# Multi-stage transformer with several attention types, modulated feed-forwards and a context stream

A Trainium2 kernel in Tile, and a series of changes to it. Each change is traced through the code, then its result is given.

The main activations stay in eight SBUF tiles `x0` to `x7`, and `emit` runs feed-forward, attention and pooling stages over them, each inside its own PSUM and SBUF pools. Weights stream in through `raw`, and `unit` splits each piece into a high and a low part in `whi` and `wlo`, so that `mm3` builds a product from three TensorE matmuls in one PSUM bank. VectorE and ScalarE evacuate the banks, apply gates and norms, and write the next stage's operands. Side work, first the modulation sums and later the context stream, waits in `self.extra` and is run by `tick` between the matmuls of the feed-forwards. Semaphores and slot releases are generated from tile accesses, so the order of first writes and the `bufs` of each tag decide what can proceed.

## The inputs

The reference program's inputs, by name, type and shape:

~~~text
x: float32 [1, 512, 1024]
ffn1_norm: float32 [2, 1024]
ffn1_w_gate: float32 [2, 1024, 2816]
ffn1_w_up: float32 [2, 1024, 2816]
ffn1_w_down: float32 [2, 2816, 1024]
ffn2_norm: float32 [2, 1024]
ffn2_w_gate: float32 [2, 1024, 2816]
ffn2_w_up: float32 [2, 1024, 2816]
ffn2_w_down: float32 [2, 2816, 1024]
mix_norm: float32 [2, 1024]
ev_w_in: float32 [1, 1024, 2840]
ev_w_out: float32 [1, 1024, 1024]
nsa_cmp_pos_k: float32 [1, 32, 64]
nsa_cmp_pos_v: float32 [1, 32, 64]
nsa_cmp_k_w1: float32 [1, 2048, 128]
nsa_cmp_k_w2: float32 [1, 128, 64]
nsa_cmp_v_w1: float32 [1, 2048, 128]
nsa_cmp_v_w2: float32 [1, 128, 64]
mla_w_in: float32 [1, 1024, 416]
mla_q_norm: float32 [1, 256]
mla_kv_norm: float32 [1, 128]
mla_w_uq: float32 [1, 256, 1536]
mla_w_ukv: float32 [1, 128, 2048]
mla_w_out: float32 [1, 1024, 1024]
final_norm: float32 [1024]
c_2: float32 [1, 1024]
ctx_2: float32 [1, 256, 1024]
c_ctx_2: float32 [1024]
ada_w_2: float32 [2, 1024, 6144]
ada_b_2: float32 [2, 6144]
norm_w_2: float32 [2, 2, 1024]
pool_w_2: float32 [1, 4, 256, 256]
pool_b_2: float32 [1, 1024]
pool_scale_2: float32 [1, 1024]
attn_w_qkv_2: float32 [1, 1024, 1536]
attn_q_gain_2: float32 [1, 128]
attn_k_gain_2: float32 [1, 128]
attn_w_o_2: float32 [1, 1024, 1024]
ret_w_in_2: float32 [0, 1024, 6144]
ret_decay_logit_2: float32 [0, 2, 4]
ret_gn_w_2: float32 [0, 2048]
ret_w_out_2: float32 [0, 2048, 1024]
ffn_w_up_2: float32 [2, 1024, 5632]
ffn_conv_w_2: float32 [2, 3, 5632]
ffn_conv_b_2: float32 [2, 5632]
ffn_w_down_2: float32 [2, 2816, 1024]
~~~

## The kernel

This version passes the check below. Parts that the changes do not touch are left out, as marked.

~~~python
import math
from contextlib import ExitStack, contextmanager
import numpy as np
import concourse.bacc as bacc
import concourse.bass as bass
import concourse.tile as tile
from concourse import mybir
from concourse.bass_utils import run_bass_kernel_spmd
F32 = mybir.dt.float32
F32R = mybir.dt.float32r
BF = mybir.dt.bfloat16
I32 = mybir.dt.int32
AF = mybir.ActivationFunctionType
OP = mybir.AluOpType
AX = mybir.AxisListType
PSUM = bass.MemoryType.PSUM
D, S, C, FF = 1024, 512, 256, 2816
KD = D // 128
KF = FF // 128
NB = S // 128
EPS = 1e-6
NEG = -1e30
PARTS = ((0, 8), (8, 16), (16, 22))
EV_GROUPS = (
# ... lines 25 to 31 left out
EV_W = tuple(sum(n for _, n in g) for g in EV_GROUPS)
def _rope_np(theta, pos, dims):
    inv = (np.float32(theta) ** (-np.arange(0, dims, 2, dtype=np.float32) / np.float32(dims))).astype(np.float32)
    ang = pos.astype(np.float32)[:, None] * inv[None, :]
    return np.cos(ang).astype(np.float32), np.sin(ang).astype(np.float32)
def _by_block(t):
    return np.ascontiguousarray(t.reshape(NB, 128, -1).transpose(1, 0, 2))
def constants():
    f = np.float32
    c = {}
    p = np.arange(128)
    c["ident"] = np.eye(128, dtype=f)
    c["causal"] = np.where(p[None, :] <= p[:, None], 0.0, NEG).astype(f)
    d = p[:, None] + 384 - np.arange(512)[None, :]
    cnt = ((d >= 0) & (d <= 128)).astype(int) + ((d >= 0) & (d % 4 == 0)) + ((d >= 0) & (d % 16 == 0))
    c["dil"] = np.where(cnt > 0, np.log(np.maximum(cnt, 1)) * 8.0, NEG).astype(f)
    t = np.arange(S)
    n = np.arange(32)
    ok = (16 * n[None, :] + 31 <= t[:, None]) & (n[None, :] < 31)
    c["cmpneg"] = _by_block(np.where(ok, 0.0, NEG).astype(f))
    c["cmpone"] = _by_block(ok.astype(f))
    co, si = _rope_np(500000.0, t, 16)
    c["ropep"] = _by_block(np.concatenate([co, co, -si, si], 1))
    co, si = _rope_np(500000.0, t, 32)
    c["ropem"] = _by_block(np.concatenate([co, co, -si, si], 1))
    cr, sr = _rope_np(10000.0, t // 64, 64)
    cc, sc = _rope_np(10000.0, t % 64, 64)
    c["ropea"] = _by_block(np.concatenate([cr, cr, cc, cc, -sr, sr, -sc, sc], 1))
    band = np.zeros((4, 3, 128, 144), f)
    for g, w in enumerate((2, 4, 8, 16)):
        lo, hi = np.clip(t - w // 2, 0, S), np.clip(t + w // 2, 0, S)
        full = ((t[:, None] >= lo[None, :]) & (t[:, None] < hi[None, :])) / (hi - lo)[None, :].astype(f) - np.eye(S)
        for v, b in enumerate((0, 1, 3)):
            a, z = max(0, 128 * b - 8), min(S, 128 * b + 136)
            band[g, v, :, :z - a] = full[128 * b:128 * b + 128, a:z]
    c["band"] = np.ascontiguousarray(band.transpose(2, 0, 1, 3)).reshape(128, 12 * 144)
    edge = np.ones((4, 2, 8), f)
    for g, w in enumerate((2, 4, 8, 16)):
        for e in range(8):
            if e < w // 2:
# ... lines 72 to 77 left out
def _cols(v):
    return np.asarray(v).reshape(-1, 128).T
COLS = {}
def _pack_cols(a):
    parts, at = [], 0
    for name, v in a:
        m = _cols(v)
        COLS[name] = (at, m.shape[1])
        at += m.shape[1]
        parts.append(m)
    return np.ascontiguousarray(np.concatenate(parts, 1))
def _ktiles(w):
    return w.reshape(w.shape[0] // 128, 128, w.shape[1])
def _up(wa, wb):
    k, n = wa.shape
    a = wa.reshape(KD, 128, n // 128, 128).transpose(2, 1, 0, 3)
    b = wb.reshape(KD, 128, n // 128, 128).transpose(2, 1, 0, 3)
    return np.ascontiguousarray(np.stack([a, b], 2)).reshape(n // 128, 128, 2048)
def _pairs(w, k0, k1):
    n = w.shape[1]
    t = w[k0 * 128:k1 * 128].reshape(k1 - k0, 128, n // 256, 2, 128).transpose(2, 1, 3, 0, 4)
    return np.ascontiguousarray(t).reshape(n // 256, 128, 2 * (k1 - k0) * 128)
def _down(w):
    out = np.zeros((12, 128, 2048), w.dtype)
    for i, (k0, k1) in enumerate(PARTS):
        out[4 * i:4 * i + 4, :, :2 * (k1 - k0) * 128] = _pairs(w, k0, k1)
    return out
# ... lines 105 to 113 left out
def pack(i):
# ... lines 115 to 154 left out
    aw = i["ada_w_2"].reshape(2, KD, 128, 24, 256).transpose(0, 3, 2, 1, 4)
    o["adaw"] = np.ascontiguousarray(aw).reshape(2, 24, 128, 2048)
    pk, pv = (i[f"nsa_cmp_pos_{n}"][0].reshape(16, 2, 64).transpose(1, 2, 0).reshape(128, 16) for n in "kv")
    cols = [("f1", i["ffn1_norm"]), ("f2", i["ffn2_norm"]), ("mix", i["mix_norm"]), ("fin", i["final_norm"]),
            ("nw", i["norm_w_2"]), ("pb", i["pool_b_2"]), ("psc", i["pool_scale_2"]), ("ab", i["ada_b_2"]),
            ("mq", i["mla_q_norm"]), ("mkv", i["mla_kv_norm"]),
            ("cw", i["ffn_conv_w_2"]), ("cb", i["ffn_conv_b_2"]), ("c", i["c_2"]), ("cc", i["c_ctx_2"]),
# ... lines 162 to 165 left out
class Net:
    def __init__(self, tc, aps, ctx):
        self.tc, self.nc, self.a, self.ctx = tc, tc.nc, aps, ctx
        nc = self.nc
        self.cst = ctx.enter_context(tc.tile_pool(name="cst", bufs=1))
        self.wp = ctx.enter_context(tc.tile_pool(name="wp", bufs=1))
        self.act = ctx.enter_context(tc.tile_pool(name="act", bufs=1))
        self.extra, self.later, self.ticks, self.every = [], [], 0, 2
        self.x = []
        for k in range(KD):
            t = self.cst.tile([128, S], F32, name=f"x{k}")
            nc.sync.dma_start(t, aps["xT"][:, k])
            self.x.append(t)
        self.cols = self.cst.tile([128, aps["cols"].shape[1]], F32, name="cols")
        nc.scalar.dma_start(self.cols, aps["cols"])
        self.ident = self.cst.tile([128, 128], F32, name="ident")
        nc.scalar.dma_start(self.ident, aps["ident"])
        self.identr = self.cst.tile([128, 128], F32R, name="identr")
        nc.vector.tensor_copy(self.identr, self.ident)
        self.identb = self.cst.tile([128, 128], BF, name="identb")
        nc.vector.tensor_copy(self.identb, self.ident)
        causal = self.act.tile([128, 128], F32, name="causal", tag="dg", bufs=2)
        nc.scalar.dma_start(causal, aps["causal"])
        self.maskb = self.cst.tile([128, 128], BF, name="maskb")
        nc.vector.tensor_copy(self.maskb, causal)
        self.ones = self.cst.tile([128, 128], F32, name="ones")
        nc.vector.memset(self.ones, 1.0)
        self.mean = self.cst.tile([128, 1], F32, name="mean")
        nc.vector.memset(self.mean, 1.0 / D)
    def col(self, name, i, n=1):
        at, w = COLS[name]
        assert i + n <= w
        return self.cols[:, at + i:at + i + n]
    @contextmanager
    def phase(self, name, **banks):
        with self.psum(name, **banks):
            with self.sbuf(name) as tp:
                yield tp
    @contextmanager
    def psum(self, name, **banks):
        with self.tc.tile_pool(name=name + "_ps", bufs=1, space=PSUM, reuse_waits="tile") as ps:
            self.ps, self.banks = ps, banks
            yield ps
    @contextmanager
    def sbuf(self, name):
        with self.tc.tile_pool(name=name + "_sb", bufs=1, reuse_waits="tile") as tp:
            self.tp = tp
            yield tp
    def bank(self, tag, name=None, dt=F32, n=512):
        return self.ps.tile([128, n], dt, name=name or tag, tag=tag, bufs=self.banks[tag])
    def tmp(self, tag, bufs, n=512, dt=F32, shape=None, name=None):
        return self.tp.tile(shape or [128, n], dt, name=name or tag, tag=tag, bufs=bufs)
    def raw(self, src, n=2048):
        t = self.wp.tile([128, 2048], F32, name="raw", tag="raw", bufs=2)
        self.nc.sync.dma_start(t[:, :n], src)
        return t
    def unit(self, src, n=2048, chunk=1024):
        nc = self.nc
        raw = self.raw(src, n)
        out = []
        for at in range(0, n, chunk):
            m = min(chunk, n - at)
            h = self.wp.tile([128, 1024], F32R, name="whi", tag="whi", bufs=3)
            l = self.wp.tile([128, 1024], F32R, name="wlo", tag="wlo", bufs=3)
            nc.scalar.copy(h[:, :m], raw[:, at:at + m])
            nc.vector.tensor_tensor(l[:, :m], raw[:, at:at + m], h[:, :m], op=OP.subtract)
            out.append((h, l))
        return out, chunk
    @staticmethod
    def blk(u, at, n=128):
        u, chunk = u
        h, l = u[at // chunk]
        at %= chunk
        assert at + n <= chunk
        return h[:, at:at + n], l[:, at:at + n]
    def mm3(self, ps, w, x, start, stop):
        mm = self.nc.tensor.matmul
        mm(ps, w[0], x[0], start=start, stop=False)
        mm(ps, w[0], x[1], start=False, stop=False)
        mm(ps, w[1], x[0], start=False, stop=stop)
    def split(self, h, l, src, scale=None):
        nc = self.nc
        if scale is None:
            nc.scalar.copy(h, src)
            nc.vector.tensor_tensor(l, src, h, op=OP.subtract)
        else:
            nc.scalar.activation(h, src, AF.Copy, scale=scale)
            nc.vector.scalar_tensor_tensor(l, src, scale, h, op0=OP.mult, op1=OP.subtract)
    def rsqrt(self, y, v, tmp):
        nc = self.nc
        nc.vector.tensor_scalar(tmp.bitcast(I32), v.bitcast(I32), 1, None, op0=OP.logical_shift_right)
        nc.vector.tensor_scalar(y.bitcast(I32), tmp.bitcast(I32), -1.0, float(0x5F3759DF), op0=OP.mult, op1=OP.add)
        for _ in range(3):
            nc.vector.tensor_tensor(tmp, y, y, op=OP.mult)
            nc.vector.scalar_tensor_tensor(tmp, tmp, -0.5, v, op0=OP.mult, op1=OP.mult)
            nc.vector.scalar_tensor_tensor(y, tmp, 1.5, y, op0=OP.add, op1=OP.mult)
    def pair(self, k):
        h = self.act.tile([128, S], F32R, name="xh", tag=f"xh{k}")
        l = self.act.tile([128, S], F32R, name="xl", tag=f"xl{k}")
        return h, l
    def squares(self, ss, k, src, scale=1.0):
# ... lines 267 to 269 left out
        else:
            q = self.act.tile([128, S], F32, name="sq", tag="sq", bufs=2)
# ... lines 272 to 274 left out
    def newss(self, n=S):
        t = self.act.tile([128, S], F32, name="ss", tag="ss", bufs=2)
        return t[:, :n]
    def scaled(self, g):
        xs, ss = [None] * KD, []
        def split(k):
            xs[k] = self.pair(k)
            self.split(*xs[k], self.x[k], g(k))
        def sq(k):
            if not ss:
                ss.append(self.newss())
            self.squares(ss[0], k, self.x[k])
        return (xs, ss), split, sq
    def meansq(self, ss, tag="ps", rows=D):
# ... lines 289 to 293 left out
        v = self.act.tile([128, 16], F32, name="rv", tag="rv", bufs=4)
        return ps[:, 0:n], v, n
    def rnorm(self, ss, tag="ps"):
        nc = self.nc
        ps, v, n = self.meansq(ss, tag)
        nc.vector.tensor_scalar(v[:, 0:n], ps, EPS, None, op0=OP.add)
        self.rsqrt(v[:, 4:4 + n], v[:, 0:n], v[:, 8:8 + n])
        return v[:, 4:4 + n]
    def roots(self, ss, ss2):
        nc = self.nc
        r1 = self.rnorm(ss)
        ps, v, n = self.meansq(ss2)
        nc.vector.tensor_tensor(v[:, 0:n], ps, r1, op=OP.mult)
        nc.vector.tensor_tensor(v[:, 0:n], v[:, 0:n], r1, op=OP.mult)
        nc.vector.tensor_scalar(v[:, 0:n], v[:, 0:n], EPS, None, op0=OP.add)
        self.rsqrt(v[:, 4:4 + n], v[:, 0:n], v[:, 8:8 + n])
        nc.vector.tensor_tensor(v[:, 12:12 + n], v[:, 4:4 + n], r1, op=OP.mult)
        return r1, v[:, 12:12 + n]
    def spread(self, r, tag="ps", name="R"):
        nc = self.nc
        n = r.shape[1]
        ps = self.bank(tag, "pR")
        for b in range(n):
            dg = self.act.tile([128, 128], F32, name="dg", tag="dg", bufs=2)
            nc.vector.tensor_scalar(dg, self.ident, r[:, b:b + 1], None, op0=OP.mult)
            nc.tensor.matmul(ps[:, b * 128:b * 128 + 128], self.ones, dg, start=True, stop=True)
        R = self.tmp(name, 1)
        nc.scalar.copy(R[:, :n * 128], ps[:, :n * 128])
        return R[:, :n * 128]
    def swiglu(self, f, op, after):
        nc = self.nc
        xs, ss = op
        with self.phase(f"ffn{f}", ps=8):
            R = None
            wait = []
            def evac(j, pg, pu):
                gt = self.tmp("gt", 3)
                nc.vector.tensor_tensor(gt, pg, R, op=OP.mult)
                nc.scalar.activation(gt, gt, AF.Silu)
                ut = self.tmp("ut", 3)
                nc.vector.tensor_tensor(ut, pu, R, op=OP.mult)
                nc.vector.tensor_tensor(ut, ut, gt, op=OP.mult)
                h = self.tmp("ah", 10, dt=F32R)
                l = self.tmp("al", 10, dt=F32R)
                self.split(h, l, ut)
                al.append((h, l))
            for i, (k0, k1) in enumerate(PARTS):
                al = []
                for j in range(k0, k1):
                    u = self.unit(self.a["up"][f, j])
                    pg, pu = self.bank("ps", "pg"), self.bank("ps", "pu")
                    for k in range(KD):
                        self.mm3(pg, self.blk(u, k * 128), xs[k], k == 0, k == KD - 1)
                    for k in range(KD):
                        self.mm3(pu, self.blk(u, 1024 + k * 128), xs[k], k == 0, k == KD - 1)
                    if j == 0:
                        r = self.rnorm(ss[0])
                        wait = [(j, pg, pu)]
                        continue
                    if j == 1:
                        R = self.spread(r)
                        evac(*wait[0])
                    evac(j, pg, pu)
                    self.tick()
                n = k1 - k0
                for m2 in range(4):
                    u = self.unit(self.a["down"][f, 4 * i + m2, :, :2 * n * 128], 2 * n * 128)
                    for mm in range(2):
                        m = 2 * m2 + mm
                        ps = self.bank("ps", "pd")
                        for k in range(n):
                            self.mm3(ps, self.blk(u, (mm * n + k) * 128), al[k], k == 0, k == n - 1)
                        nc.vector.scalar_tensor_tensor(self.x[m], ps, 0.5, self.x[m], op0=OP.mult, op1=OP.add)
                        if i == 2:
                            for fn in after:
                                fn(m)
                    self.tick()
            self.flush()
    def tick(self):
        self.ticks += 1
        if self.ticks % self.every == 0:
            self.flush()
            if self.extra:
                self.later = [fn() for fn in self.extra.pop(0)]
    def flush(self):
        for fn in self.later:
            if fn is not None:
                fn()
        self.later = []
    def residual(self, src, moving, after, late, gate=None):
        nc = self.nc
        for m2 in range(4):
            u = self.unit(src[m2])
            for mm in range(2):
                m = 2 * m2 + mm
                ps = self.bank("s", "pd")
                for k in range(KD):
                    self.mm3(ps, self.blk(u, (mm * KD + k) * 128), moving[k], k == 0, k == KD - 1)
                g = 1.0 if gate is None else gate(m)
                nc.vector.scalar_tensor_tensor(self.x[m], ps, g, self.x[m], op0=OP.mult, op1=OP.add)
                for fn in after:
                    fn(m)
        for fn in late:
            for m in range(KD):
                fn(m)
    def rope(self, view, half, tab):
        nc = self.nc
        h = view.shape[1]
        w = 2 * half
        t = self.tmp("ropet", 2, shape=[128, h, w], name="rt")
        u = self.tmp("ropeu", 2, shape=[128, h, w], name="ru")
        def tb(a, b):
            return tab[:, None, a:b].to_broadcast([128, h, b - a])
        nc.vector.tensor_tensor(t, view, tb(0, w), op=OP.mult)
        nc.vector.tensor_tensor(u[:, :, 0:half], view[:, :, half:w], tb(w, w + half), op=OP.mult)
        nc.vector.tensor_tensor(u[:, :, half:w], view[:, :, 0:half], tb(w + half, 2 * w), op=OP.mult)
        nc.vector.tensor_tensor(view, t, u, op=OP.add)
    def project(self, units, n, xs, evac, nb=NB, tag="s"):
        ps = {}
        for half in range(2):
# ... lines 414 to 473 left out
    def store(self, p):
        def done(bank):
            self.o[p] = self.pair(p)
            self.split(*self.o[p], bank)
        return done
# ... lines 479 to 488 left out
    def even(self, op, after, late):
# ... lines 490 to 492 left out
        SC = 0.125
        self.o = [None] * KD
        with self.phase("ev", s=4, t=2, o=2) as keep:
            rp = keep.tile([128, NB, 32], F32, name="rp")
            nc.scalar.dma_start(rp, a["ropep"])
            cneg = keep.tile([128, NB, 32], F32, name="cneg")
            nc.scalar.dma_start(cneg, a["cmpneg"])
            cone = keep.tile([128, NB, 32], F32, name="cone")
            nc.scalar.dma_start(cone, a["cmpone"])
            gates = keep.tile([128, NB, 24], F32, name="gates")
            VN = [keep.tile([128, 256], F32, name=f"vn{b}") for b in range(NB)]
            tq, tk, tv = [[keep.tile([128, 512], F32, name=f"t{n}{b}") for b in range(NB)] for n in "qkv"]
            kcT = keep.tile([128, 2, 32], F32, name="kcT")
            VB = keep.tile([128, 2, 2, 128], F32, name="VB")
            nc.vector.memset(VB, 0.0)
            QT = [keep.tile([128, 2, S], F32R, name="QT", tag="QT", bufs=4) for _ in range(4)]
            KT = [keep.tile([128, 2, 2, S], F32R, name="KT", tag="KT", bufs=2) for _ in range(2)]
# ... lines 510 to 512 left out
                def scale_into(dst, ps, b, n=512):
                    nc.scalar.activation(dst, ps[:, :n], AF.Copy, scale=r[:, b:b + 1])
# ... lines 515 to 522 left out
                def ev1(b, ps):
                    g1[b] = self.tmp("g1", 4)
                    scale_into(g1[b], ps, b)
                    v = g1[b].rearrange("p (h d) -> p h d", d=64)
                    self.rope(v[:, :, 0:16], 8, rp[:, b])
                def ev2(b, ps):
                    scale_into(VN[b], ps, b, 256)
                    nc.scalar.activation(gates[:, b], ps[:, 256:280], AF.Copy, scale=r[:, b:b + 1])
                def ev3(b, ps):
                    scale_into(tq[b], ps, b)
                    self.rope(tq[b].rearrange("p (h d) -> p h d", d=64)[:, :, 0:16], 8, rp[:, b])
                def ev4(b, ps):
                    scale_into(tk[b], ps, b)
                    self.rope(tk[b].rearrange("p (h d) -> p h d", d=64)[:, :, 0:16], 8, rp[:, b])
                def ev5(b, ps):
                    scale_into(tv[b], ps, b)
                def units(g):
                    n = EV_W[g]
                    return [a["evin"][2 * g + i, :, :4 * n] for i in range(2)]
# ... lines 542 to 622 left out
            with self.sbuf("ev_b") as tp:
                dl = self.act.tile([128, 512], F32, name="dl", tag="sq", bufs=2)
                nc.scalar.dma_start(dl, a["dil"])
                dmask = [tp.tile([128, 640], F32R, name=f"dm{i}") for i in range(2)]
# ... lines 627 to 630 left out
                def compressed(b):
# ... lines 632 to 650 left out
                    return sc
                def compressed_turn(b, sc):
                    t = self.bank("t", "ct")
                    for g in range(2):
                        nc.tensor.transpose(t[:, g * 128:g * 128 + 128],
                                            sc[:, 4 * g:4 * g + 4].rearrange("p h n -> p (h n)"), self.ident)
                    for g in range(2):
                        nc.scalar.copy(PTc[g][:, b * 128:b * 128 + 128], t[:, g * 128:g * 128 + 128])
# ... lines 659 to 665 left out
                def causal_qk(q, kh, kl):
                    def qk(s, i, n):
                        qb = q[:, i * 128:i * 128 + 128]
                        nc.tensor.matmul(s[:, :n], qb, kh[:, :n], start=True, stop=False)
                        nc.tensor.matmul(s[:, :n], qb, kl[:, :n], start=False, stop=False)
                        nc.tensor.matmul(s[:, i * 128:i * 128 + 128], self.identb, self.maskb, start=False, stop=True)
                    return qk
                def dil_qk(q, kh, kl):
                    def qk(s, i, n):
                        qb = q[:, i * 128:i * 128 + 128]
                        nc.tensor.matmul(s[:, :n], qb, kh[:, :n], start=True, stop=False)
                        nc.tensor.matmul(s[:, :n], qb, kl[:, :n], start=False, stop=False)
                        m = (3 - i) * 128
                        nc.tensor.matmul(s[:, :n], self.identr, dmask[0][:, m:m + n], start=False, stop=False)
                        nc.tensor.matmul(s[:, :n], self.identr, dmask[1][:, m:m + n], start=False, stop=True)
# ... lines 681 to 684 left out
                    def done(bank, p=p, g=g):
                        nc.tensor.matmul(bank, VB[:, g, p % 2], PTc[g], start=False, stop=True)
                        self.store(p)(bank)
# ... lines 688 to 696 left out
                def prep(p):
                    qt = keep.tile([128, 2, S], F32R, name="QT", tag="QT", bufs=4)
                    kt = keep.tile([128, 2, 2, S], F32R, name="KT", tag="KT", bufs=2)
# ... lines 700 to 725 left out
    def mla(self, op, after, late):
# ... lines 727 to 731 left out
        with self.phase("ml", s=4, t=2, o=2) as keep:
            rm = keep.tile([128, NB, 64], F32, name="rm")
            nc.scalar.dma_start(rm, a["ropem"])
            kr = keep.tile([128, NB, 2, 32], F32R, name="kr")
            cT = [[keep.tile([128, S], F32R, name=f"cT{c}{hl}") for hl in range(2)] for c in range(3)]
# ... lines 737 to 764 left out
            with self.sbuf("ml_b") as tp:
                tok, V, job = {}, {}, {}
                def at(c, b):
                    return tuple(x[:, b * 128:b * 128 + 128] for x in cT[c])
# ... lines 769 to 807 left out
                def qk(p, hh):
                    def fn(s, i, n):
                        big = job[p]
                        qb = slice(i * 128, i * 128 + 128)
                        mm = nc.tensor.matmul
                        mm(s[:, :n], big[:, 0, 0, hh, qb], big[:, 1, 0, hh, :n], start=True, stop=False)
                        mm(s[:, :n], big[:, 0, 1, hh, qb], big[:, 1, 0, hh, :n], start=False, stop=False)
                        mm(s[:, :n], big[:, 0, 0, hh, qb], big[:, 1, 1, hh, :n], start=False, stop=False)
                        mm(s[:, qb], self.identb, self.maskb, start=False, stop=True)
                    return fn
                units = []
                for p in range(8):
                    for i in range(NB):
                        for hh in range(2):
                            h4 = 2 * (p % 2) + hh
                            units.append(dict(
                                i=i, qk=qk(p, hh), gate=None,
                                v=lambda j, p=p, h4=h4: V[p // 2, j][:, 64 * h4:64 * h4 + 64],
                                first=True, last=True, done=self.store(p) if hh == 1 else None))
                prep(0)
                for p in range(1, 8):
                    units[8 * p - 8]["pre"] = lambda p=p: prep(p)
                self.units_attention(units, scale)
            self.residual(a["mlaout"], self.o, after, late)
    def silu_small(self, dst, src):
        nc = self.nc
        nc.scalar.activation(dst, src, AF.Silu)
    def ada_setup(self, pool):
        nc = self.nc
        self.sc = [self.cst.tile([128, KD], F32, name=f"silu{i}") for i in range(2)]
        for i, n in enumerate(("c", "cc")):
            nc.scalar.activation(self.sc[i], self.col(n, 0, KD), AF.Silu)
        self.mod = [self.cst.tile([128, 48], F32, name=f"mod{i}") for i in range(4)]
        accs = {}
        def gather(l, j):
            raw = self.tmp("adaw", 1, 2048)
            nc.sync.dma_start(raw, self.a["adaw"][l, j])
            for c in range(2):
                if l == 1 and c == 1 and j >= 8:
                    continue
                acc = accs[l, j, c] = self.tmp("adaacc", 3, 256)
                for k in range(KD):
                    w = raw[:, 256 * k:256 * k + 256]
                    s = self.sc[c][:, k:k + 1]
                    if k == 0:
                        nc.vector.tensor_scalar(acc, w, s, None, op0=OP.mult)
                    else:
                        nc.vector.scalar_tensor_tensor(acc, w, s, acc, op0=OP.mult, op1=OP.add)
        def total(l, j):
            ps = self.bank("ps", "pa")
            for c in range(2):
                if (l, j, c) not in accs:
                    continue
                acc = accs[l, j, c]
                for i in range(2):
                    nc.tensor.matmul(ps[:, 2 * c + i:2 * c + i + 1], acc[:, 128 * i:128 * i + 128],
                                     self.ones[:, 0:1], start=True, stop=True)
                nc.vector.tensor_tensor(self.mod[2 * l + c][:, 2 * j:2 * j + 2], ps[:, 2 * c:2 * c + 2],
                                        self.col("ab", 48 * l + 2 * j, 2), op=OP.add)
        def job(l, j):
            gather(l, j)
            return lambda: total(l, j)
        self.extra += [[lambda l=l, j=j: job(l, j)] for l in range(2) for j in range(24)]
    def mods(self, i, j):
        return lambda k: self.mod[i][:, 8 * j + k:8 * j + k + 1]
    def gain(self, name, l, j, i, extra=None):
        nc = self.nc
        t = self.cst.tile([128, KD], F32, name=name)
        nc.vector.scalar_tensor_tensor(t, self.mod[i][:, 8 * j:8 * j + 8], 1.0, self.col("nw", l * KD, KD),
                                       op0=OP.add, op1=OP.mult)
        if extra is not None:
            nc.vector.tensor_tensor(t, t, extra, op=OP.mult)
        return lambda k: t[:, k:k + 1]
    def modulate(self, dst, x, R, A, sh):
        nc = self.nc
# ... lines 883 to 885 left out
        nc.scalar.activation(dst[0], xr, AF.Identity, bias=sh, scale=A)
        nc.vector.tensor_scalar(xr, xr, A, sh, op0=OP.mult, op1=OP.add)
        nc.vector.tensor_tensor(dst[1], xr, dst[0], op=OP.subtract)
    def cpair(self, k):
        return [self.cp.tile([128, C], F32R, name=f"c{n}", tag=f"c{n}{k}") for n in "hl"]
# ... lines 891 to 923 left out
    def pool_gains(self, name, i):
        nc = self.nc
        t = self.cst.tile([128, 2, KD], F32, name=name)
        nc.vector.tensor_tensor(t[:, 0], self.mod[i][:, 16:24], self.col("psc", 0, KD), op=OP.mult)
        nc.vector.tensor_tensor(t[:, 1], t[:, 0], self.col("pb", 0, KD), op=OP.mult)
        return (lambda m: t[:, 0, m:m + 1]), (lambda m: t[:, 1, m:m + 1])
    def ssq(self, src):
        ss = []
        def sq(k):
            if not ss:
                n = src[k].shape[1]
                ss.append(self.newss() if n == S else self.cp.tile([128, n], F32, name="css", tag="css", bufs=2))
            self.squares(ss[0], k, src[k])
        return ss, sq
    def conv_ffn(self, l, streams, after):
        nc = self.nc
        with self.phase(f"cf{l}", ps=8):
            W = sum(st["n"] for st in streams)
            def conv(ps, n, m, dst):
                nc.scalar.activation(dst, ps[:, :n], AF.Identity, bias=self.col("cb", 44 * l + m),
                                     scale=self.col("cw", (3 * l + 1) * 44 + m))
                nc.vector.scalar_tensor_tensor(dst[:, 1:n], ps[:, 0:n - 1], self.col("cw", 3 * l * 44 + m),
                                               dst[:, 1:n], op0=OP.mult, op1=OP.add)
                nc.vector.scalar_tensor_tensor(dst[:, 0:n - 1], ps[:, 1:n], self.col("cw", (3 * l + 2) * 44 + m),
                                               dst[:, 0:n - 1], op0=OP.mult, op1=OP.add)
# ... lines 949 to 987 left out
    def context(self):
        nc = self.nc
        a = self.a
        self.cps = ExitStack()
        self.cp = cp = self.cps.enter_context(
            self.tc.tile_pool(name="second", bufs=1, reuse_waits="tile", side="right"))
        self.ctx_tiles = ctx = [cp.tile([128, C], F32, name=f"ctx{k}") for k in range(KD)]
        self.edge = cp.tile([128, 64], F32, name="edge")
        self.hc = hc = [None] * KD
        box = {}
        def load():
            for k in range(KD):
                nc.sync.dma_start(ctx[k], a["ctxT"][:, k])
            nc.sync.dma_start(self.edge, a["edge"])
            box["g1"] = self.gain("cg1", 0, 1, 1)
            box["g2"] = self.gain("cg2", 1, 4, 1)
            box["sg"] = self.pool_gains("csg", 1)
        def stats():
            cs, sq = self.ssq(ctx)
            for k in range(KD):
                sq(k)
            box["ss"] = cs[0]
        def root():
            box["r"] = self.rnorm(box["ss"])
        def wide():
            box["R"] = self.spread(box["r"], name="Rc")
            box["ops"] = []
        def operand(k):
            box["ops"].append(self.cpair(k))
            self.pool_operand(k, ctx[k], box["R"], box["g1"](k), self.mods(1, 0)(k), box["ops"][k])
        def mix():
            self.pool_out(box["ops"], C, *box["sg"], ctx, ())
        def mod(k):
            hc[k] = self.cpair(k)
            self.modulate(hc[k], ctx[k], box["R"], box["g2"](k), self.mods(1, 3)(k))
        def shift():
            w = self.raw(a["poolw"])
            ps = [self.bank("ps", "psh") for _ in range(2)]
            for g in range(4):
                for k in range(2):
                    nc.tensor.matmul(ps[g // 2][0:1, 256 * (g % 2):256 * (g % 2) + 256], self.mods(0, 0)(2 * g + k),
                                     w[:, (2 * g + k) * 256:(2 * g + k) * 256 + 256], start=k == 0, stop=k == 1)
            row = self.tmp("shrow", 1, 1024)
            for i in range(2):
                nc.scalar.copy(row[0:1, 512 * i:512 * i + 512], ps[i][0:1])
            box["row"] = row
        def shift2():
            self.shw = cp.tile([128, 1024], F32, name="shw")
            for i in range(2):
                ps = self.bank("ps", "psb")
                nc.tensor.matmul(ps, self.ones[0:1, :], box["row"][0:1, 512 * i:512 * i + 512], start=True, stop=True)
                nc.scalar.copy(self.shw[:, 512 * i:512 * i + 512], ps)
        self.extra = [[load], [stats], [root], [wide]]
        self.extra += [[lambda k=k: operand(k)] for k in range(KD)]
        self.extra += [[mix], [stats], [root], [wide]]
        self.extra += [[lambda k=k: mod(k), lambda k=k: mod(k + 1)] for k in range(0, KD, 2)]
        self.extra += [[shift], [shift2]]
    def second(self, op, fin):
        nc = self.nc
        a = self.a
        assert not self.extra
        if True:
            xa, ss1 = op
            ctx, hc = self.ctx_tiles, self.hc
            gf = self.col("fin", 0, KD)
            cg3 = self.gain("cg3", 2, 1, 3)
            x2 = self.gain("xg2", 1, 4, 0)
# ... lines 1055 to 1057 left out
            with self.phase("pool", ps=8) as tp:
                band = tp.tile([128, 12, 144], F32, name="band")
                nc.scalar.dma_start(band, a["band"].rearrange("p (v n) -> p v n", v=12))
                u = self.unit(a["poolw"])
                zt = [tp.tile([128, 1024], F32, name=f"z{b}") for b in range(NB)]
                r1 = None
                for half in range(2):
                    zp = [self.bank("ps", "pz") for _ in range(NB)]
                    for g in (2 * half, 2 * half + 1):
                        for b in range(NB):
                            for k in range(2):
                                x = tuple(t[:, b * 128:b * 128 + 128] for t in xa[2 * g + k])
                                self.mm3(zp[b][:, 256 * (g % 2):256 * (g % 2) + 256], x,
                                         self.blk(u, (2 * g + k) * 256, 256), k == 0, k == 1)
                    if half == 0:
                        for b in range(NB):
                            nc.scalar.copy(zt[b][:, 0:512], zp[b])
                r1, v = self.roots(ss1[0], fin[0])
                for half, z in ((0, zt), (1, zp)):
                    for b in range(NB):
                        nc.vector.scalar_tensor_tensor(zt[b][:, 512 * half:512 * half + 512], z[b][:, 0:512], v[:, b:b + 1],
                                                       self.shw[:, 512 * half:512 * half + 512],
                                                       op0=OP.mult, op1=OP.add)
                R1 = self.spread(r1, name="Rb")
                xs_, sq = self.ssq(self.x)
                y = []
                for m in range(KD):
                    t = self.tmp("xr", 2)
                    nc.vector.tensor_tensor(t, self.x[m], R1, op=OP.mult)
                    nc.scalar.activation(self.x[m], t, AF.Identity, bias=bsg(m), scale=gf[:, m:m + 1])
                    ps = self.bank("ps", "pp")
                    parts = [(b, 128 * b, 128 * b + 128) for b in range(NB)]
                    parts += [(b, 128 * b + 128, 128 * b + 136) for b in range(NB - 1)]
                    parts += [(b, 128 * b - 8, 128 * b) for b in range(1, NB)]
                    for i, (b, lo, hi) in enumerate(parts):
                        vr, o = 3 * (m // 2) + (0, 1, 1, 2)[b], max(0, 128 * b - 8)
                        nc.tensor.matmul(ps[:, lo:hi], zt[b][:, 128 * m:128 * m + 128], band[:, vr, lo - o:hi - o],
                                         start=i == 0, stop=i == len(parts) - 1)
                    nc.vector.scalar_tensor_tensor(self.x[m], ps, sg(m), self.x[m], op0=OP.mult, op1=OP.add)
                    sq(m)
                R = self.spread(self.rnorm(xs_[0]))
                hx = []
                for k in range(KD):
                    hx.append(self.pair(k))
                    self.modulate(hx[k], self.x[k], R, x2(k), self.mods(0, 3)(k))
            if self.stop == 7:
                return self.cps.close()
            cs, csq = self.ssq(ctx)
            xs_, xsq = self.ssq(self.x)
            self.conv_ffn(0, [dict(n=C, xs=hc, res=ctx, gate=self.mods(1, 5), after=(csq,)),
                              dict(n=S, xs=hx, res=self.x, gate=self.mods(0, 5), after=(xsq,))], ())
            if self.stop == 8:
                return self.cps.close()
            with self.phase("an", ps=8):
                R = self.spread(self.rnorm(cs[0]))
                hc = []
                for k in range(KD):
                    hc.append(self.cpair(k))
                    self.modulate(hc[k], ctx[k], R, cg3(k), self.mods(3, 0)(k))
                R = self.spread(self.rnorm(xs_[0]))
                hx = []
                for k in range(KD):
                    hx.append(self.pair(k))
                    self.modulate(hx[k], self.x[k], R, x3(k), self.mods(2, 0)(k))
            xs_, sq = self.ssq(self.x)
# ... lines 1123 to 1125 left out
            with self.phase("fn", ps=8):
                R = self.spread(self.rnorm(xs_[0]))
# ... lines 1128 to 1131 left out
            def out(m):
                nc.sync.dma_start(a["out_0_dram"][:, m], self.x[m])
# ... lines 1134 to 1163 left out
    def attend(self, hx, hc, after):
# ... lines 1165 to 1168 left out
        NK = S + C
        with self.sbuf("at") as keep, ExitStack() as self.ctx2:
            ra = keep.tile([128, NB, 256], F32, name="ra")
            nc.scalar.dma_start(ra, a["ropea"])
            gn = keep.tile([128, 256], F32, name="gn")
            nc.scalar.dma_start(gn, a["gains"].to_broadcast([128, 256]))
            KT = [keep.tile([128, 2, NK], F32R, name=f"KTa{i}") for i in range(2)]
            VT = [[keep.tile([128, 256], F32R, name=f"va{b}{i}") for i in range(2)] for b in range(6)]
            def turn(t, h, dst, col):
                hl = self.tmp("hl", 2, shape=[128, 2, 4, 128], dt=F32R)
                self.split(hl[:, 0, :h], hl[:, 1, :h], t.rearrange("p (h d) -> p h d", h=h))
# ... lines 1180 to 1185 left out
            with self.psum("ata", s=6, t=2):
                def evkv(b, ps):
                    kt[b] = keep.tile([128, 256], F32, name=f"kt{b}")
                    nc.scalar.copy(kt[b], ps[:, 0:256])
                    self.split(VT[b][0], VT[b][1], ps[:, 256:512])
# ... lines 1191 to 1204 left out
                qpool = self.ctx2.enter_context(self.tc.tile_pool(name="atq", bufs=1, reuse_waits="tile"))
                QT = [[qpool.tile([128, 4, S], F32R, name=f"QTa{g}{i}") for i in range(2)] for g in range(2)]
                with self.sbuf("ata"):
                    def postkv():
                        self.head_norm([kt[b] for b in range(6)], 2, gn[:, 128:256])
                        for b in range(6):
                            if b < NB:
                                self.axial(kt[b].rearrange("p (h d) -> p h d", h=2), ra[:, b])
                            turn(kt[b], 2, KT, 128 * b)
                    qt = {}
                    def evq(g):
                        def fn(b, ps):
                            qt[g, b] = self.tmp("qt", 5)
                            nc.scalar.copy(qt[g, b], ps)
                        return fn
                    def postq(g):
                        self.head_norm([qt[g, b] for b in range(NB)], 4, gn[:, 0:128])
                        for b in range(NB):
                            self.axial(qt[g, b].rearrange("p (h d) -> p h d", h=4), ra[:, b])
                            turn(qt[g, b], 4, QT[g], 128 * b)
# ... lines 1225 to 1281 left out
def emit(tc, aps, stop=None):
    with ExitStack() as ctx:
# ... lines 1284 to 1286 left out
        def norm(name, l):
            return lambda k: net.col(name, l * KD + k)
        op, f, q = net.scaled(norm("f1", 0))
        for k in range(KD):
            f(k)
            q(k)
        net.ada_setup(None)
        def steps(op):
            nxt, f, q = net.scaled(norm("mix", 0))
            yield net.swiglu(0, op, (f, q))
            op = nxt
            nxt, f, q = net.scaled(norm("f2", 0))
            yield net.even(op, (q,), (f,))
            op = nxt
            nxt, f, q = net.scaled(norm("f1", 1))
            yield net.swiglu(1, op, (f, q))
            op = nxt
            nxt, f, q = net.scaled(norm("mix", 1))
            yield net.swiglu(2, op, (f, q))
            op = nxt
            nxt, f, q = net.scaled(norm("f2", 1))
            yield net.mla(op, (q,), (f,))
            op = nxt
            net.context()
            net.every = 1
            gx = net.gain("xg1", 0, 1, 0, net.col("fin", 0, KD))
            nxt, f, q = net.scaled(gx)
            s2 = []
            def q2(k):
                if not s2:
                    s2.append(net.newss())
                net.squares(s2[0], k, net.x[k], net.col("fin", k))
            yield net.swiglu(3, op, (f, q, q2))
            yield net.second(nxt, s2)
        for i, _ in enumerate(steps(op)):
            if stop is not None and i + 1 >= min(stop, 7):
                break
        if stop is not None:
            for k in range(KD):
                nc.sync.dma_start(aps["out_0_dram"][:, k], net.x[k])
def kernel(**inputs):
    arrays = pack(inputs)
    nc = bacc.Bacc("TRN2", target_bir_lowering=False, num_devices=1)
    aps = {}
    for name, v in arrays.items():
        aps[name] = nc.dram_tensor(name, v.shape, mybir.dt.from_np(v.dtype), kind="ExternalInput").ap()
    aps["out_0_dram"] = nc.dram_tensor("out_0_dram", (128, KD, S), F32, kind="ExternalOutput").ap()
# ... lines 1334 to 1339 left out
~~~

## The check

Each version is built for the chip and then run in the instruction-level simulator with its race detector on. The run must end, and the outputs must be finite and agree with the reference within bounds. A version can fail by a data race (a PSUM bank conflict among them), a semaphore race, a deadlock, NaN or inf, wrong values, a read of memory that it has not written, or a refusal by the build. The simulator fills memory that was never written with NaN and refuses most reads of bytes that still belong to an earlier tile. Tile gives a tile its slot at its first write; tiles of one tag take their slots in the order in which the code first writes them, while other ready work may be reordered; a deadlock over slots is found when the kernel is built.

## Change 1, to the kernel above

~~~diff
--- before.py
+++ after.py
@@ -358,11 +358,14 @@
                 n = k1 - k0
                 for m2 in range(4):
                     u = self.unit(self.a["down"][f, 4 * i + m2, :, :2 * n * 128], 2 * n * 128)
-                    for mm in range(2):
+                    pd = [self.bank("ps", "pd") for _ in range(2)]
+                    steps = [(mm, k) for mm in range(2) for k in range(n)]
+                    if m2 == 0:
+                        steps.sort(key=lambda t: t[1] >= n - 2)
+                    for mm, k in steps:
+                        self.mm3(pd[mm], self.blk(u, (mm * n + k) * 128), al[k], k == 0, k == n - 1)
+                    for mm, ps in enumerate(pd):
                         m = 2 * m2 + mm
-                        ps = self.bank("ps", "pd")
-                        for k in range(n):
-                            self.mm3(ps, self.blk(u, (mm * n + k) * 128), al[k], k == 0, k == n - 1)
                         nc.vector.scalar_tensor_tensor(self.x[m], ps, 0.5, self.x[m], op0=OP.mult, op1=OP.add)
                         if i == 2:
                             for fn in after:
~~~

The change claims both `pd` banks of a down-projection pair before its matmuls and, for `m2 == 0`, moves the last two `k` steps of both banks to the end. Two things are to be checked: whether each `pd` bank still gets its `start` matmul first and its `stop` matmul last, and whether both chunks of the unit in `whi` and `wlo` stay held until the reordered matmuls have read them.

Each `pd` tile has 512 fp32 columns, one whole 2 KiB bank, so the two sums share no bank. For `m2 == 0` with `n` = 8 the key `t[1] >= n - 2` is false for `k` 0 to 5, and the sort is stable. Bank 0 runs `k` 0 to 5, bank 1 runs 0 to 5, then bank 0 runs 6 and 7 and bank 1 does the same. With `n` = 6 the cut falls after `k` = 3. Inside each bank `k` still rises from 0 to `n - 1`, so `start` is first, `stop` is last, and the `scalar_tensor_tensor` reads follow every step.

`unit` fills two of the three `whi` slots and two of the three `wlo` slots. For `n` = 8, bank 0 reads chunk 0 and bank 1 reads chunk 1. A tile is released after its last accessor, so chunk 0 stays until bank 0's `k` = 7, past bank 1's `k` = 5. The next unit takes the third slot and waits for chunk 0. No `m2 == 0` matmul needs that next unit, so they finish and the wait ends.

Verdict: it passes the check.

Result: the version passed the check.

## Change 2, to the kernel above

~~~diff
--- before.py
+++ after.py
@@ -1070,12 +1070,12 @@
                                 self.mm3(zp[b][:, 256 * (g % 2):256 * (g % 2) + 256], x,
                                          self.blk(u, (2 * g + k) * 256, 256), k == 0, k == 1)
                     if half == 0:
-                        for b in range(NB):
-                            nc.scalar.copy(zt[b][:, 0:512], zp[b])
+                        zp0 = zp
                 r1, v = self.roots(ss1[0], fin[0])
-                for half, z in ((0, zt), (1, zp)):
+                n = 0
+                for half, z in enumerate((zp0, zp)):
                     for b in range(NB):
-                        nc.vector.scalar_tensor_tensor(zt[b][:, 512 * half:512 * half + 512], z[b][:, 0:512], v[:, b:b + 1],
+                        nc.vector.scalar_tensor_tensor(zt[b][:, 512 * half:512 * half + 512], z[b], v[:, b:b + 1],
                                                        self.shw[:, 512 * half:512 * half + 512],
                                                        op0=OP.mult, op1=OP.add)
                 R1 = self.spread(r1, name="Rb")
@@ -1086,13 +1086,11 @@
                     nc.vector.tensor_tensor(t, self.x[m], R1, op=OP.mult)
                     nc.scalar.activation(self.x[m], t, AF.Identity, bias=bsg(m), scale=gf[:, m:m + 1])
                     ps = self.bank("ps", "pp")
-                    parts = [(b, 128 * b, 128 * b + 128) for b in range(NB)]
-                    parts += [(b, 128 * b + 128, 128 * b + 136) for b in range(NB - 1)]
-                    parts += [(b, 128 * b - 8, 128 * b) for b in range(1, NB)]
-                    for i, (b, lo, hi) in enumerate(parts):
-                        vr, o = 3 * (m // 2) + (0, 1, 1, 2)[b], max(0, 128 * b - 8)
-                        nc.tensor.matmul(ps[:, lo:hi], zt[b][:, 128 * m:128 * m + 128], band[:, vr, lo - o:hi - o],
-                                         start=i == 0, stop=i == len(parts) - 1)
+                    for b in range(NB):
+                        lo, hi = max(0, 128 * b - 8), min(S, 128 * b + 136)
+                        vr = (0, 1, 1, 2)[b]
+                        nc.tensor.matmul(ps[:, lo:hi], zt[b][:, 128 * m:128 * m + 128],
+                                         band[:, 3 * (m // 2) + vr, 0:hi - lo], start=b == 0, stop=b == NB - 1)
                     nc.vector.scalar_tensor_tensor(self.x[m], ps, sg(m), self.x[m], op0=OP.mult, op1=OP.add)
                     sq(m)
                 R = self.spread(self.rnorm(xs_[0]))
~~~

The change leaves the first half's sums in `zp0` instead of copying them to `zt`, and merges the pool's band matmuls into one per block over overlapping columns. Two things are to be checked: whether `roots` can get its `ps` banks while `zp0` and `zp` wait for `v`, and whether the overlapping `ps[:, lo:hi]` writes accumulate where columns are shared and overwrite elsewhere.

The phase is opened with `ps=8`. Each `half` makes `NB` = 4 `pz` tiles in tag `ps`, so the two halves first write eight tiles. With `zp0 = zp` nothing reads the first four before `roots`, and the only readers of all eight are the `scalar_tensor_tensor` lines, which need `v[:, b:b + 1]`.

`v` comes out of `self.roots(ss1[0], fin[0])`. Its first step is `rnorm`, whose `meansq` returns a `ps` slice from tag `ps`: a ninth tile, first written after the eight. It waits for a slot. A slot is released only when a `scalar_tensor_tensor` has read its `pz`; that instruction waits for `v`; `v` waits for the ninth tile. With eight of eight held, the circle is closed, and TensorE's later matmuls stand behind it.

On the chip the band writes are sound. The first, with `start`, covers columns 0 to 135; the next covers 120 to 263. By the Trainium skill's page "PSUM — Partial Sum Buffer", columns whose written bit is set accumulate and cleared ones are overwritten, so 120 to 135 add and 136 to 263 start afresh.

Verdict: it deadlocks.

Result: the version deadlocked.

~~~text
DeadlockException: Deadlock detected!
Tile raw_18441 (needed by I-18442, InstDMACopy from kernel.py::220) is waiting for a slot of tag 'raw' (without tag= or offset=, a tile's tag is its name) of pool 'wp' (bufs=2); all of that tag's slots are held by raw_18181, raw_18311.
Tile pr_17797 (needed by I-17798, InstMatmult from kernel.py::293) is waiting for a slot of tag 'ps' of pool 'pool_ps' (bufs=8); all of that tag's slots are held by pz_17693, pz_17694, pz_17695, pz_17696, pz_17745, pz_17746, pz_17747, pz_17748.
Tile whi_18187 (needed by I-18189, InstTensorCopy from kernel.py::230) is waiting for a slot of tag 'whi' (without tag= or offset=, a tile's tag is its name) of pool 'wp' (bufs=3); all of that tag's slots are held by whi_18053, whi_18057, whi_18183.
[cut]
~~~

## Change 3, to the kernel above

~~~diff
--- before.py
+++ after.py
@@ -42,6 +42,7 @@
     p = np.arange(128)
     c["ident"] = np.eye(128, dtype=f)
     c["causal"] = np.where(p[None, :] <= p[:, None], 0.0, NEG).astype(f)
+    c["sel"] = (p[:, None] % 32 == np.arange(32)[None, :]).astype(f)
     d = p[:, None] + 384 - np.arange(512)[None, :]
     cnt = ((d >= 0) & (d <= 128)).astype(int) + ((d >= 0) & (d % 4 == 0)) + ((d >= 0) & (d % 16 == 0))
     c["dil"] = np.where(cnt > 0, np.log(np.maximum(cnt, 1)) * 8.0, NEG).astype(f)
@@ -369,6 +370,7 @@
                                 fn(m)
                     self.tick()
             self.flush()
+            self.totals()
     def tick(self):
         self.ticks += 1
         if self.ticks % self.every == 0:
@@ -838,14 +840,16 @@
         for i, n in enumerate(("c", "cc")):
             nc.scalar.activation(self.sc[i], self.col(n, 0, KD), AF.Silu)
         self.mod = [self.cst.tile([128, 48], F32, name=f"mod{i}") for i in range(4)]
-        accs = {}
+        parts = {}
+        sel = self.cst.tile([128, 32], F32, name="sel")
+        nc.scalar.dma_start(sel, self.a["sel"])
         def gather(l, j):
             raw = self.tmp("adaw", 1, 2048)
             nc.sync.dma_start(raw, self.a["adaw"][l, j])
             for c in range(2):
                 if l == 1 and c == 1 and j >= 8:
                     continue
-                acc = accs[l, j, c] = self.tmp("adaacc", 3, 256)
+                acc = self.tmp("adaacc", 2, 256)
                 for k in range(KD):
                     w = raw[:, 256 * k:256 * k + 256]
                     s = self.sc[c][:, k:k + 1]
@@ -853,21 +857,27 @@
                         nc.vector.tensor_scalar(acc, w, s, None, op0=OP.mult)
                     else:
                         nc.vector.scalar_tensor_tensor(acc, w, s, acc, op0=OP.mult, op1=OP.add)
-        def total(l, j):
-            ps = self.bank("ps", "pa")
-            for c in range(2):
-                if (l, j, c) not in accs:
-                    continue
-                acc = accs[l, j, c]
-                for i in range(2):
-                    nc.tensor.matmul(ps[:, 2 * c + i:2 * c + i + 1], acc[:, 128 * i:128 * i + 128],
-                                     self.ones[:, 0:1], start=True, stop=True)
-                nc.vector.tensor_tensor(self.mod[2 * l + c][:, 2 * j:2 * j + 2], ps[:, 2 * c:2 * c + 2],
-                                        self.col("ab", 48 * l + 2 * j, 2), op=OP.add)
-        def job(l, j):
-            gather(l, j)
-            return lambda: total(l, j)
-        self.extra += [[lambda l=l, j=j: job(l, j)] for l in range(2) for j in range(24)]
+                t = self.tmp("adat", 1, 256)
+                nc.vector.transpose(t, acc)
+                if (l, c) not in parts:
+                    parts[l, c] = [self.tmp("adapart", 4, 192), j, j]
+                p = parts[l, c]
+                p[2] = j + 1
+                nc.vector.reduce_sum(p[0][:, 8 * j:8 * j + 8], t.rearrange("p (b j) -> p b j", j=32),
+                                     axis=AX.X)
+        def totals():
+            for (l, c), (p, j0, j1) in parts.items():
+                ps = self.bank("ps", "pa")
+                r = p.rearrange("p (c q) -> p q c", q=4)
+                lo, hi = 2 * j0, 2 * j1
+                for q in range(4):
+                    nc.tensor.matmul(ps[32 * q:32 * q + 32, lo:hi], sel, r[:, q, lo:hi], start=True, stop=True,
+                                     tile_position=(0, 32 * q))
+                nc.vector.tensor_tensor(self.mod[2 * l + c][:, lo:hi], ps[:, lo:hi],
+                                        self.col("ab", 48 * l + lo, hi - lo), op=OP.add)
+            parts.clear()
+        self.totals = totals
+        self.extra += [[lambda l=l, j=j: gather(l, j)] for l in range(2) for j in range(24)]
     def mods(self, i, j):
         return lambda k: self.mod[i][:, 8 * j + k:8 * j + k + 1]
     def gain(self, name, l, j, i, extra=None):
~~~

The change sums each modulation product by 32×32 transposes and `reduce_sum` into `adapart`, and finishes with `sel` matmuls in `totals` at each feed-forward's end. Two things are to be checked: whether block, quadrant and column indices carry every sum to its place in `mod`, and whether `totals` reads only `adapart` columns written in the same phase, before `mod` is used.

`nc.vector.transpose` turns each 32×32 block in place, as the Trainium skill's page "VectorE: DVE Perf Modes" describes. A value at row 32a+s, column 32b+r of `acc` moves to row 32a+r, column 32b+s. `reduce_sum` then leaves quadrant a's share of output 256j+32b+r in column 8j+b. `sel` adds the four quadrants. `r[:, q, c]` is column 4c+q, so q = b mod 4 and c = 2j + b // 4. The sum lands at row 32q+r, column c, which is output 128c+32q+r, the layout of `mod` and `ab`. Four `start=True` matmuls share a bank but write four different quadrants, and the skill's page "PSUM — Partial Sum Buffer" confines the clearing to the quadrants written.

A phase has 33 ticks, so the three phases can pop 16, 17 and 16 times, enough for 48 jobs. Jobs pop in order, so columns 8·`j0` to 8·`j1`−1 are all written in that phase, and `totals` reads exactly those. The second phase uses all four keys against `bufs` 4. The first printed reader of `mod`, `net.gain("xg1", ...)`, follows three `totals`.

Verdict: it passes the check.

Result: the version passed the check.

## Change 4, on top of change 3

~~~diff
--- before.py
+++ after.py
@@ -171,7 +171,7 @@
         self.cst = ctx.enter_context(tc.tile_pool(name="cst", bufs=1))
         self.wp = ctx.enter_context(tc.tile_pool(name="wp", bufs=1))
         self.act = ctx.enter_context(tc.tile_pool(name="act", bufs=1))
-        self.extra, self.later, self.ticks, self.every = [], [], 0, 2
+        self.extra, self.left = [], 0
         self.x = []
         for k in range(KD):
             t = self.cst.tile([128, S], F32, name=f"x{k}")
@@ -327,6 +327,7 @@
         with self.phase(f"ffn{f}", ps=8):
             R = None
             wait = []
+            self.left = KF + 8
             def evac(j, pg, pu):
                 gt = self.tmp("gt", 3)
                 nc.vector.tensor_tensor(gt, pg, R, op=OP.mult)
@@ -350,6 +351,7 @@
                     if j == 0:
                         r = self.rnorm(ss[0])
                         wait = [(j, pg, pu)]
+                        self.tick()
                         continue
                     if j == 1:
                         R = self.spread(r)
@@ -368,20 +370,16 @@
                         if i == 2:
                             for fn in after:
                                 fn(m)
-                    self.tick()
-            self.flush()
+                    if i < 2:
+                        self.tick()
             self.totals()
     def tick(self):
-        self.ticks += 1
-        if self.ticks % self.every == 0:
-            self.flush()
-            if self.extra:
-                self.later = [fn() for fn in self.extra.pop(0)]
-    def flush(self):
-        for fn in self.later:
-            if fn is not None:
+        self.left -= 1
+        if self.extra:
+            for fn in self.extra.pop(0)[1:]:
                 fn()
-        self.later = []
+        if self.extra and self.left and self.extra[0][0] is not None:
+            self.extra[0][0]()
     def residual(self, src, moving, after, late, gate=None):
         nc = self.nc
         for m2 in range(4):
@@ -843,28 +841,29 @@
         parts = {}
         sel = self.cst.tile([128, 32], F32, name="sel")
         nc.scalar.dma_start(sel, self.a["sel"])
-        def gather(l, j):
-            raw = self.tmp("adaw", 1, 2048)
-            nc.sync.dma_start(raw, self.a["adaw"][l, j])
-            for c in range(2):
-                if l == 1 and c == 1 and j >= 8:
-                    continue
-                acc = self.tmp("adaacc", 2, 256)
-                for k in range(KD):
-                    w = raw[:, 256 * k:256 * k + 256]
-                    s = self.sc[c][:, k:k + 1]
-                    if k == 0:
-                        nc.vector.tensor_scalar(acc, w, s, None, op0=OP.mult)
-                    else:
-                        nc.vector.scalar_tensor_tensor(acc, w, s, acc, op0=OP.mult, op1=OP.add)
-                t = self.tmp("adat", 1, 256)
-                nc.vector.transpose(t, acc)
-                if (l, c) not in parts:
-                    parts[l, c] = [self.tmp("adapart", 4, 192), j, j]
-                p = parts[l, c]
-                p[2] = j + 1
-                nc.vector.reduce_sum(p[0][:, 8 * j:8 * j + 8], t.rearrange("p (b j) -> p b j", j=32),
-                                     axis=AX.X)
+        raws = {}
+        def load(l, j):
+            raws[l, j] = self.tmp("adaw", 1, 2048)
+            nc.sync.dma_start(raws[l, j], self.a["adaw"][l, j])
+        def gather(l, j, c):
+            if (l, j) not in raws:
+                load(l, j)
+            raw = raws[l, j]
+            acc = self.tmp("adaacc", 2, 256)
+            for k in range(KD):
+                w = raw[:, 256 * k:256 * k + 256]
+                s = self.sc[c][:, k:k + 1]
+                if k == 0:
+                    nc.vector.tensor_scalar(acc, w, s, None, op0=OP.mult)
+                else:
+                    nc.vector.scalar_tensor_tensor(acc, w, s, acc, op0=OP.mult, op1=OP.add)
+            t = self.tmp("adat", 1, 256)
+            nc.vector.transpose(t, acc)
+            if (l, c) not in parts:
+                parts[l, c] = [self.tmp("adapart", 4, 192), j, j]
+            p = parts[l, c]
+            p[2] = j + 1
+            nc.vector.reduce_sum(p[0][:, 8 * j:8 * j + 8], t.rearrange("p (b j) -> p b j", j=32), axis=AX.X)
         def totals():
             for (l, c), (p, j0, j1) in parts.items():
                 ps = self.bank("ps", "pa")
@@ -877,7 +876,11 @@
                                         self.col("ab", 48 * l + lo, hi - lo), op=OP.add)
             parts.clear()
         self.totals = totals
-        self.extra += [[lambda l=l, j=j: gather(l, j)] for l in range(2) for j in range(24)]
+        for l in range(2):
+            for j in range(24):
+                self.extra.append((lambda l=l, j=j: load(l, j), lambda l=l, j=j: gather(l, j, 0)))
+                if l == 0 or j < 8:
+                    self.extra.append((None, lambda l=l, j=j: gather(l, j, 1)))
     def mods(self, i, j):
         return lambda k: self.mod[i][:, 8 * j + k:8 * j + k + 1]
     def gain(self, name, l, j, i, extra=None):
@@ -1047,11 +1050,11 @@
                 ps = self.bank("ps", "psb")
                 nc.tensor.matmul(ps, self.ones[0:1, :], box["row"][0:1, 512 * i:512 * i + 512], start=True, stop=True)
                 nc.scalar.copy(self.shw[:, 512 * i:512 * i + 512], ps)
-        self.extra = [[load], [stats], [root], [wide]]
-        self.extra += [[lambda k=k: operand(k)] for k in range(KD)]
-        self.extra += [[mix], [stats], [root], [wide]]
-        self.extra += [[lambda k=k: mod(k), lambda k=k: mod(k + 1)] for k in range(0, KD, 2)]
-        self.extra += [[shift], [shift2]]
+        self.extra = [(None, load), (None, stats), (None, root), (None, wide)]
+        self.extra += [(None, lambda k=k: operand(k)) for k in range(KD)]
+        self.extra += [(None, mix), (None, stats), (None, root), (None, wide)]
+        self.extra += [(None, lambda k=k: mod(k), lambda k=k: mod(k + 1)) for k in range(0, KD, 2)]
+        self.extra += [(None, shift), (None, shift2)]
     def second(self, op, fin):
         nc = self.nc
         a = self.a
@@ -1318,7 +1321,6 @@
             yield net.mla(op, (q,), (f,))
             op = nxt
             net.context()
-            net.every = 1
             gx = net.gain("xg1", 0, 1, 0, net.col("fin", 0, KD))
             nxt, f, q = net.scaled(gx)
             s2 = []
~~~

The change runs one job per tick, splits the modulation jobs by `c`, and issues the next `adaw` load a tick ahead unless `self.left` is zero. Two things are to be checked: whether every `raws[l, j]` tile is loaded and read by both its `gather` calls within one phase, and whether the ticks before `context` replaces `self.extra` suffice for all modulation jobs.

The modulation list has 48 entries for `l` = 0, two per `j`. For `l` = 1 it has 16 for `j` below 8 and 16 single ones, so 80 in all. A feed-forward ticks 22 times in the up loops and 8 times in the down loops of `i < 2`. These 30 ticks match `KF + 8`, so `self.left` is zero at the phase's last tick, `j` = 21, and no load is issued ahead there.

The first phase pops entries 0 to 29 and ends with `gather(0, 14, 1)`. The second starts with `gather(0, 15, 0)`, which finds no `raws` entry and loads it, and ends at entry 59, `gather(1, 5, 1)`. The third takes 60 to 79. No pair straddles a phase. Inside one, the second entry of a pair carries `None`, so the next `load` comes only after both readers, and the single `adaw` slot is released to it.

Three phases give 90 ticks against 80 entries, so the list is empty before `context` replaces it. The 22 context entries then fit in the last feed-forward's 30 ticks, and `assert not self.extra` holds.

Verdict: it passes the check.

Result: the version passed the check.

## Change 5, on top of change 4

~~~diff
--- before.py
+++ after.py
@@ -327,7 +327,7 @@
         with self.phase(f"ffn{f}", ps=8):
             R = None
             wait = []
-            self.left = KF + 8
+            self.left = KF + 6
             def evac(j, pg, pu):
                 gt = self.tmp("gt", 3)
                 nc.vector.tensor_tensor(gt, pg, R, op=OP.mult)
@@ -344,10 +344,11 @@
                 for j in range(k0, k1):
                     u = self.unit(self.a["up"][f, j])
                     pg, pu = self.bank("ps", "pg"), self.bank("ps", "pu")
-                    for k in range(KD):
-                        self.mm3(pg, self.blk(u, k * 128), xs[k], k == 0, k == KD - 1)
-                    for k in range(KD):
-                        self.mm3(pu, self.blk(u, 1024 + k * 128), xs[k], k == 0, k == KD - 1)
+                    steps = [(p, o, k) for p, o in ((pg, 0), (pu, 1024)) for k in range(KD)]
+                    if j == 0:
+                        steps.sort(key=lambda t: t[2])
+                    for p, o, k in steps:
+                        self.mm3(p, self.blk(u, o + k * 128), xs[k], k == 0, k == KD - 1)
                     if j == 0:
                         r = self.rnorm(ss[0])
                         wait = [(j, pg, pu)]
@@ -357,7 +358,8 @@
                         R = self.spread(r)
                         evac(*wait[0])
                     evac(j, pg, pu)
-                    self.tick()
+                    if j < k1 - 1:
+                        self.tick()
                 n = k1 - k0
                 for m2 in range(4):
                     u = self.unit(self.a["down"][f, 4 * i + m2, :, :2 * n * 128], 2 * n * 128)
@@ -370,7 +372,7 @@
                         if i == 2:
                             for fn in after:
                                 fn(m)
-                    if i < 2:
+                    if i < 2 or m2 == 0:
                         self.tick()
             self.totals()
     def tick(self):
~~~

The change interleaves the `pg` and `pu` matmuls by `k` at `j == 0`, moves some ticks, and sets `self.left` to `KF + 6`. Two things are to be checked: whether the new ticks bring `self.left` to zero exactly at each phase's last tick, with all jobs popped before `context`, and whether both `gather` calls of each `raws[l, j]` still fall in one phase.

The up loops now tick at `j` 0 to 6, 8 to 14 and 16 to 20, which is 19 ticks. The down loops tick eight times for `i < 2` and once at `i` = 2, `m2 == 0`. The sum is 28, and `KF + 6` is 28, so `self.left` reaches zero at that very last tick and no load is issued ahead of the pool's end. Three phases give 84 ticks against 80 modulation entries, and the 22 context entries fit in the last phase's 28.

The first 48 entries are the pairs of `l` = 0 and the next 16 the pairs of `l` = 1 with `j` below 8. The first phase pops 0 to 27, ending with `gather(0, 13, 1)`. The second pops 28 to 55, ending with `gather(1, 3, 1)`. The third pops 56 to 79. Every cut is at an even index, so both readers of a tile share its phase.

At `j == 0` the sort by `t[2]` alternates `pg` and `pu`, two separate banks. In each, `k` runs 0 to 7, so `start` and `stop` keep their ends.

Verdict: it passes the check.

Result: the version passed the check.

## Change 6, on top of change 4

~~~diff
--- before.py
+++ after.py
@@ -327,7 +327,6 @@
         with self.phase(f"ffn{f}", ps=8):
             R = None
             wait = []
-            self.left = KF + 8
             def evac(j, pg, pu):
                 gt = self.tmp("gt", 3)
                 nc.vector.tensor_tensor(gt, pg, R, op=OP.mult)
~~~

The change deletes the line that sets `self.left` at the start of each feed-forward, so it counts down from its initial value throughout. Two things are to be checked: whether every `raws[l, j]` tile that `tick` loads ahead is read by `gather` before its phase's pool closes, and whether the single `adaw` slot is released by its last reader before the next load writes it.

In the version it starts from, `__init__` sets `self.left` to 0, and `tick` subtracts one each time. Without the deleted line it is −1, −2 and so on, and the test `self.left` is true at every tick. The first feed-forward has 30 ticks and pops entries 0 to 29, the last being `gather(0, 14, 1)`. With `self.left` at −30, `tick` then calls `load(0, 15)`, whose tile lies in the `ffn0` pool.

Its readers, `gather(0, 15, 0)` and `gather(0, 15, 1)`, are emitted only in `swiglu(1)`, after `even`. The `ffn0` pool closes with `adaw` held, and `ev` opens over that space with `reuse_waits="tile"`. Projection evacuations cannot write their tile there, so four `s` banks stay held and the next projection matmul waits, with the `whi` and `raw` slots behind it. The release needs `gather`; `gather` writes `adaacc` in the `ffn1` pool, whose space `ev` must first give back; `ev` waits for the release.

Inside one phase the single `adaw` slot is sound, since each load follows the last `gather` of the tile before it.

Verdict: it deadlocks.

Result: the version deadlocked.

~~~text
DeadlockException: Deadlock detected!
Tile pj_3120 (needed by I-3121, InstMatmult from kernel.py::244) is waiting for a slot of tag 's' of pool 'ev_ps' (bufs=4); all of that tag's slots are held by pj_2950, pj_2963, pj_2976, pj_2989.
Tile whi_3178 (needed by I-3180, InstTensorCopy from kernel.py::231) is waiting for a slot of tag 'whi' (without tag= or offset=, a tile's tag is its name) of pool 'wp' (bufs=3); all of that tag's slots are held by whi_3112, whi_3116, whi_3174.
Tile raw_3324 (needed by I-3325, InstDMACopy from kernel.py::221) is waiting for a slot of tag 'raw' (without tag= or offset=, a tile's tag is its name) of pool 'wp' (bufs=2); all of that tag's slots are held by raw_3172, raw_3262.
If the tiles on a line above must be live at the same time, raise bufs= for their tag or give some of them another tag.
[cut]
~~~

## Change 7, on top of change 4

~~~diff
--- before.py
+++ after.py
@@ -171,7 +171,7 @@
         self.cst = ctx.enter_context(tc.tile_pool(name="cst", bufs=1))
         self.wp = ctx.enter_context(tc.tile_pool(name="wp", bufs=1))
         self.act = ctx.enter_context(tc.tile_pool(name="act", bufs=1))
-        self.extra, self.left = [], 0
+        self.extra, self.later, self.ticks, self.every = [], [], 0, 2
         self.x = []
         for k in range(KD):
             t = self.cst.tile([128, S], F32, name=f"x{k}")
@@ -327,7 +327,7 @@
         with self.phase(f"ffn{f}", ps=8):
             R = None
             wait = []
-            self.left = KF + 8
+            self.left = KF + 6
             def evac(j, pg, pu):
                 gt = self.tmp("gt", 3)
                 nc.vector.tensor_tensor(gt, pg, R, op=OP.mult)
@@ -344,10 +344,11 @@
                 for j in range(k0, k1):
                     u = self.unit(self.a["up"][f, j])
                     pg, pu = self.bank("ps", "pg"), self.bank("ps", "pu")
-                    for k in range(KD):
-                        self.mm3(pg, self.blk(u, k * 128), xs[k], k == 0, k == KD - 1)
-                    for k in range(KD):
-                        self.mm3(pu, self.blk(u, 1024 + k * 128), xs[k], k == 0, k == KD - 1)
+                    steps = [(p, o, k) for p, o in ((pg, 0), (pu, 1024)) for k in range(KD)]
+                    if j == 0:
+                        steps.sort(key=lambda t: t[2])
+                    for p, o, k in steps:
+                        self.mm3(p, self.blk(u, o + k * 128), xs[k], k == 0, k == KD - 1)
                     if j == 0:
                         r = self.rnorm(ss[0])
                         wait = [(j, pg, pu)]
@@ -357,20 +358,24 @@
                         R = self.spread(r)
                         evac(*wait[0])
                     evac(j, pg, pu)
-                    self.tick()
+                    if j < k1 - 1:
+                        self.tick()
                 n = k1 - k0
                 for m2 in range(4):
                     u = self.unit(self.a["down"][f, 4 * i + m2, :, :2 * n * 128], 2 * n * 128)
-                    for mm in range(2):
+                    pd = [self.bank("ps", "pd") for _ in range(2)]
+                    steps = [(mm, k) for mm in range(2) for k in range(n)]
+                    if m2 == 0:
+                        steps.sort(key=lambda t: t[1] >= n - 2)
+                    for mm, k in steps:
+                        self.mm3(pd[mm], self.blk(u, (mm * n + k) * 128), al[k], k == 0, k == n - 1)
+                    for mm, ps in enumerate(pd):
                         m = 2 * m2 + mm
-                        ps = self.bank("ps", "pd")
-                        for k in range(n):
-                            self.mm3(ps, self.blk(u, (mm * n + k) * 128), al[k], k == 0, k == n - 1)
                         nc.vector.scalar_tensor_tensor(self.x[m], ps, 0.5, self.x[m], op0=OP.mult, op1=OP.add)
                         if i == 2:
                             for fn in after:
                                 fn(m)
-                    if i < 2:
+                    if i < 2 or m2 == 0:
                         self.tick()
             self.totals()
     def tick(self):
~~~

The change interleaves the first up projection, claims both `pd` banks ahead with reordered steps, moves ticks with `self.left = KF + 6`, and initialises `later`, `ticks` and `every` in place of `left`. Two things are to be checked: whether `self.left` is set before any `tick` and reaches zero at each phase's last one, and whether each reordered bank keeps its `start` and `stop` order.

`__init__` no longer sets `left`, but `swiglu` assigns `self.left = KF + 6` before its first `tick`, and `swiglu(0, ...)` is the first stage of `steps`. `later`, `ticks` and `every` have no reader in this `tick`. The up loops tick 7 + 7 + 5 = 19 times and the down loops 8 + 1 times, so 28 ticks bring 28 to zero at `i` = 2, `m2 == 0`. The 80 modulation entries are cut at 28 and 56, both even indices inside the paired entries, so no `raws` tile crosses a phase. Three phases offer 84 ticks.

At `j == 0` the stable sort on `t[2]` alternates `pg` and `pu`. Each is its own bank, with `k` from 0 to 7. For `m2 == 0` the key `t[1] >= n - 2` sends only the last two `k` of each `pd` bank to the end, in rising order. Every bank therefore meets `k == 0` first and `k == n - 1` last. No `tick` falls between the first write of a `pd` pair and its evacuation, so the pair holds two of eight `ps` slots and then returns them.

Verdict: it passes the check.

Result: the version passed the check.
